# A change to a kernel

A Trainium2 kernel in raw Bass. Each change is traced through the code before it is run; then its result is given, and at the end why.

## The inputs

From the reference program:

~~~python
D_MODEL = 1024
BATCH = 1
SEQ = 1024
DEPTH = 2
HEAD_DIM = 64
BRANCH_WIDTH = D_MODEL
A_Q_HEADS = BRANCH_WIDTH // HEAD_DIM
A_KV_HEADS = 2
A_WINDOW = 128
B_Q_HEADS = BRANCH_WIDTH // HEAD_DIM
B_KV_HEADS = 4
B_PAIRS = ((128, 1), (512, 4), (2048, 16))
N_GROUPS = len(B_PAIRS)
BLOCK = 128
ROT_DIM = HEAD_DIM // 4
ROPE_THETA = 500000.0
EPS = 1e-6
N_MIXERS = 2
N_A = (DEPTH + 1) // 2
N_B = DEPTH // 2
A_COLS = (A_Q_HEADS + 2 * A_KV_HEADS) * HEAD_DIM + BRANCH_WIDTH
B_GROUP_COLS = (B_Q_HEADS + 2 * B_KV_HEADS) * HEAD_DIM
B_COLS = N_GROUPS * B_GROUP_COLS + BRANCH_WIDTH
SCALE = HEAD_DIM ** -0.5
GRID_W = 64
CTX_LEN = 256
N_HEADS = 8
KV_HEADS = 2
GROUP = N_HEADS // KV_HEADS
HEAD_DIM_2 = D_MODEL // N_HEADS
Q_DIM = N_HEADS * HEAD_DIM_2
KV_DIM = KV_HEADS * HEAD_DIM_2
AXIS_DIM = HEAD_DIM_2 // 2
AXIS_PAIRS = AXIS_DIM // 2
ROPE_THETA_2 = 10000.0
Q_BLOCK = 128
ATTN_SCALE = 1.0 / math.sqrt(HEAD_DIM_2)
POOL_WINDOWS = (2, 4, 8, 16)
D_FF = 2816
CONV_W = 3
def setup_inputs(seed=0):
    out = dict(first_inputs(seed))
    for name, value in second_inputs(seed + 1).items():
        if name != "x":
            out[name + "_2"] = value
    return out
def setup_inputs(seed=0):
    import zlib
    import numpy as np
    out = dict(_drawn_inputs(seed))
    spreads = {}
    factors = {'norm_a': 8.0,
     'q_gain_a': 8.0,
     'k_gain_a': 8.0,
     'sinks_a': 8.0,
     'norm_b': 8.0,
     'q_gain_b': 8.0,
     'k_gain_b': 8.0,
     'g_pre_mix_2': 30.28,
     'g_post_ffn_2': 23.6,
     'g_q_2': 64.0,
     'g_k_2': 64.0,
     'b_pool_2': 200.0,
     'pool_scale_2': 200.0,
     'conv_b_2': 200.0,
     'c_2': 2.736,
     'ctx_2': 8.0,
     'c_ctx_2': 8.0,
     'b_mod_2': 8.0,
     'g_post_mix_2': 50.023,
     'g_pre_ffn_2': 8.0,
     'w_qkv_2': 8.0,
     'w_o_2': 8.0,
     'w_pool_2': 8.0,
     'w_up_2': 2.721,
     'conv_w_2': 2.99,
     'w_down_2': 2.721}
    for name, (base, spread) in spreads.items():
        noise = np.random.default_rng([zlib.crc32(name.encode()), seed]).standard_normal(out[name].shape)
        drawn = base * np.exp(spread * noise) if base else spread * noise
        out[name] = __import__('jax').numpy.asarray(drawn.astype(out[name].dtype))
    for name, factor in factors.items():
        out[name] = (out[name] * factor).astype(out[name].dtype)
    return out
~~~

## The kernel

This version passes the check below. Parts that the changes do not touch are left out, as marked.

~~~python
from contextlib import ExitStack
import numpy as np
import concourse.bass as bass
from concourse import mybir
F32 = mybir.dt.float32
F32R = mybir.dt.float32r
ALU = mybir.AluOpType
ACT = mybir.ActivationFunctionType
AX_X = mybir.AxisListType.X
P = 128
D = 1024
KT = D // P
TILES = 8
# ... lines 14 to 32 left out
        self.sem, self.base = ctx.enter_context(nc.semaphore(name)), 0
        Count.made.append(self)
    def at(self, n):
        return self.base + n
    def passed(self, n):
        self.base += n
class Core:
    def __init__(self, nc, ctx):
# ... lines 41 to 56 left out
        self.turned = Count(nc, ctx, "turned")
        self.turned_used = Count(nc, ctx, "turned_used")
        self.shifted = Count(nc, ctx, "shifted")
# ... lines 60 to 83 left out
        self.links_act = Count(nc, ctx, "links_act")
# ... lines 85 to 87 left out
        self.ready0 = Count(nc, ctx, "ready0")
        self.ready1 = Count(nc, ctx, "ready1")
# ... lines 90 to 106 left out
        self.loads = Count(nc, ctx, "loads")
# ... lines 108 to 111 left out
        self.x_new = Count(nc, ctx, "x_new")
# ... lines 113 to 156 left out
        self.constants = Count(nc, ctx, "constants")
        self.x_kept = Count(nc, ctx, "x_kept")
# ... lines 159 to 186 left out
    def __init__(self, core, st, w, chunk0=0, at=None):
        self.core, self.w, self.chunk0, self.cw = core, w, chunk0, w.shape[3]
# ... lines 189 to 203 left out
        core, KH = self.core, KT // self.HALVES
# ... lines 205 to 218 left out
        core = self.core
# ... lines 220 to 230 left out
def project(core, T, tokens_of, mtiles, weights, chunks, dest, add=False, side=None, store=None, silu=False, unsplit=None, old=None):
# ... lines 232 to 252 left out
    with ExitStack() as st:
        if side:
            side.buffers(st)
        with nc.Block() as block:
            @block.sync
            def _(sp):
# ... lines 259 to 264 left out
                def stores(c):
                    for m in range(mtiles):
                        used, each, n = taken_by(m)
                        sp.wait_ge(used.sem, used.at((c + 1) * each + n + 1))
                        sp.dma_start(store(m, c), dest(m, c)).then_inc(core.loads.sem, 16)
# ... lines 270 to 278 left out
                if store:
                    stores(chunks - 1)
                    sp.wait_ge(core.loads.sem, core.loads.at(16 * mtiles * chunks + 16))
# ... lines 282 to 322 left out
            def _(dve):
                if even:
                    dve.nop().then_inc(core.acc_used_dve.sem, even)
                if store:
                    dve.nop().then_inc(core.loads.sem, 16)
# ... lines 328 to 333 left out
                def taken(c):
                    if side:
                        side.dve(dve, c)
                    if store:
                        dve.wait_ge(core.loads.sem, core.loads.at(16 * mtiles * c + 16))
# ... lines 339 to 350 left out
            if not add:
                @block.scalar
                def _(act):
# ... lines 354 to 356 left out
                    def taken(c):
                        if store:
                            act.wait_ge(core.loads.sem, core.loads.at(16 * mtiles * c + 16))
# ... lines 360 to 370 left out
    if store:
        core.loads.passed(16 * mtiles * chunks + 16)
# ... lines 373 to 391 left out
    at = (i % 4) * 2 * P + i // 4
# ... lines 393 to 395 left out
        self.core, self.source = core, source
    def buffers(self, st, tiles):
        core = self.core
# ... lines 399 to 407 left out
        core = self.core
# ... lines 409 to 413 left out
        core, ss, rs = self.core, self.ss[:, s:s + 1], self.rs[:, s:s + 1]
# ... lines 415 to 425 left out
        core = self.core
# ... lines 427 to 431 left out
        core = self.core
# ... lines 433 to 435 left out
def turn(core, tiles, stage, T=None, scale=None, shift=None, plain=None, ahead=None, kept=None):
    nc = core.nc
    pairs = tiles // 2
    with ExitStack() as st:
# ... lines 440 to 442 left out
        with nc.Block() as block:
            def ready(eng, m):
                if shift is not None:
                    eng.wait_ge(core.shifted.sem, core.shifted.at(m + 1))
# ... lines 447 to 462 left out
            def _(pool):
                stage.pool_start(pool)
                with pool.Fori(0, pairs) as i:
                    for s in range(2):
                        stage.pool(pool, i, s, 2 * i + s)
                    for s in range(2):
                        m = 2 * i + s
                        if shift is not None:
                            pool.wait_ge(core.turned_used.sem, core.turned_used.at(2 * m + 6))
                            pool.nop(nofuse=True)
                            pool.tensor_tensor(tmp[:, s], tmp[:, s], bcast(shift, P), ALU.add).then_inc(core.shifted.sem, 1)
# ... lines 474 to 478 left out
            def _(dve):
                dve.nop().then_inc(core.turned_used.sem, 4)
                dve.nop().then_inc(core.staged.sem, 2)
                with dve.Fori(0, pairs) as i:
# ... lines 483 to 487 left out
                    for s in range(2):
                        m = 2 * i + s
                        for b in range(2):
                            dve.wait_ge(core.turned.sem, core.turned.at(2 * m + b + 1))
# ... lines 492 to 507 left out
            def _(pe):
                with pe.Fori(0, pairs) as i:
                    for s in range(2):
                        m = 2 * i + s
                        pe.wait_ge(core.staged.sem, core.staged.at(m + 3))
                        for b in range(2):
# ... lines 514 to 517 left out
                            last.then_inc(core.turned.sem, 1)
            @block.sync
            def _(sp):
                if ahead:
                    ahead.first_loads(sp)
                if kept:
                    sp.dma_start(*kept).then_inc(core.loads.sem, 16)
                    sp.wait_ge(core.loads.sem, core.loads.at(16))
                stage.sync(sp)
    if kept:
        core.loads.passed(16)
    stage.passed()
    core.staged.passed(tiles + 2)
    core.turned.passed(2 * tiles)
    core.turned_used.passed(2 * tiles + 4)
    core.hi_done.passed(tiles)
    if shift is not None:
        core.shifted.passed(tiles)
# ... lines 536 to 574 left out
def mixer(core, T, w, groups, masks, columns, weights_at, ahead=None, by_fours=None):
# ... lines 576 to 589 left out
    with ExitStack() as st:
# ... lines 591 to 638 left out
                    def at(stage, t=t, i=i):
                        lag = LAG[stage]
                        if isinstance(i, int) and not 0 <= i - lag < ITEMS:
                            return None
                        group = cur if t >= lag else before
                        if group is None:
                            return None
                        return At(i - lag, (t - lag) % TILES, group, u if t >= lag else u - 1)
# ... lines 647 to 670 left out
        with nc.Block() as block:
            @block.sync
            def _(sp):
# ... lines 674 to 714 left out
                for g in groups:
                    sp.dma_start(g.gain, g.gain_dram.partition_broadcast(P)).then_inc(core.loads.sem, 16)
                    sp.dma_start(g.rotary, g.rotary_dram).then_inc(core.loads.sem, 16)
                for mask, dram in masks:
                    sp.dma_start(mask, dram).then_inc(core.loads.sem, 16)
# ... lines 720 to 725 left out
            def _(pool):
# ... lines 727 to 788 left out
                pool.wait_ge(core.loads.sem, core.loads.at(CONSTANTS))
# ... lines 790 to 792 left out
            def _(pe):
                def project_part(a, t, ks):
                    for k in ks:
                        if t == 0:
                            pe.wait_ge(core.split.sem, core.split.at(a.i + k + 1))
                            if by_fours and k == 0 and a.g.dilation != 1:
                                first = a.g.first == UNITS and isinstance(a.unit, int)
                                pe.wait_ge(core.shifted.sem, core.shifted.at(KT if first else 2 * KT))
# ... lines 801 to 808 left out
                def step(pe, at, t, i, u, more):
# ... lines 810 to 857 left out
                    if a and a.g.final:
# ... lines 859 to 864 left out
                        last.then_inc(core.turned.sem, 1)
                walk(pe, step)
            @block.scalar
            def _(act):
# ... lines 869 to 875 left out
                def step(act, at, t, i, u, more):
# ... lines 877 to 922 left out
                    if by_fours and isinstance(u, int) and u in (0, UNITS) and t < KT:
# ... lines 924 to 926 left out
                        act.activation(dst[:, t].rearrange("p (c r) -> p c r", c=4),
                                       src[:, t].bitcast(F32).rearrange("p (r c) -> p c r", c=4), ACT.Copy)\
                           .then_inc(core.shifted.sem, 1)
# ... lines 930 to 936 left out
                    if a and a.g.final:
                        act.wait_ge(core.turned.sem, core.turned.at(a.i - FINAL + 1))
# ... lines 939 to 941 left out
            def _(dve):
# ... lines 943 to 952 left out
                dve.wait_ge(core.loads.sem, core.loads.at(CONSTANTS))
# ... lines 954 to 956 left out
                def step(dve, at, t, i, u, more):
# ... lines 958 to 965 left out
                    if a:
                        dve.wait_ge(core.scores.sem, core.scores.at(a.i + 1))
                        if not (isinstance(a.i, int) and a.i < 4):
                            if isinstance(a.i, int) and a.i < FINAL + 4 or not a.g.final:
                                dve.wait_ge(stored[a.q].sem, stored[a.q].at(4 * (a.i - a.q) + 16))
                            else:
                                dve.wait_ge(core.turned.sem, core.turned.at(a.i - 4 - FINAL + 1))
# ... lines 973 to 982 left out
                        if sinks:
# ... lines 984 to 987 left out
                            dve.tensor_tensor(own, own, sink, ALU.min).then_inc(core.links_act.sem, 1)
                            dve.wait_ge(core.links_act.sem, core.links_act.at(a.i + 1))
# ... lines 990 to 1013 left out
                    if a:
# ... lines 1015 to 1019 left out
                        if a.g.earlier is not None:
# ... lines 1021 to 1024 left out
                            dve.tensor_tensor(least[:, a.par], both[:, 0], both[:, 1], ALU.min).then_inc(core.links_act.sem, 1)
                            dve.wait_ge(core.links_act.sem, core.links_act.at(j + 1))
# ... lines 1027 to 1079 left out
    core.turned.passed(EACH)
    core.turned_used.passed(EACH + 1)
    if NG > 1:
        for c in (core.links_act, core.weights_dve, core.expo, core.hidden, core.weighed, core.earlier_pool, core.folded):
            c.passed(ITEMS - MERGED)
        core.mins.passed(2 * EACH)
    core.loads.passed(CONSTANTS)
    core.links_dve.passed(NG)
    if by_fours:
        core.shifted.passed(2 * KT)
    if sinks:
        for c in (core.mins, core.expo, core.hidden, core.links_act, core.weighed):
# ... lines 1092 to 1098 left out
def latent_attention(core, q, columns, gain, gain_dram, rotary, kT_hi, kT_lo, v, v_low, ahead):
# ... lines 1100 to 1107 left out
    with ExitStack() as st:
# ... lines 1109 to 1126 left out
        with nc.Block() as block:
# ... lines 1128 to 1149 left out
            def _(sp):
                sp.dma_start(gain, gain_dram.partition_broadcast(P)).then_inc(core.constants.sem, 16)
# ... lines 1152 to 1330 left out
            def _(dve):
# ... lines 1332 to 1342 left out
                def query_gain(t):
                    if isinstance(t, int) and t == 0:
                        dve.wait_ge(core.constants.sem, core.constants.at(16))
# ... lines 1346 to 1401 left out
    for c, total_count in ((core.kq_rows, TILES), (core.kq_turned, 2 * TILES), (core.kq_hi, 2 * TILES),
# ... lines 1403 to 1408 left out
                           (core.constants, 16)):
# ... lines 1410 to 1412 left out
EARLY = 4
# ... lines 1414 to 1420 left out
        self.core = core
# ... lines 1422 to 1443 left out
class FeedForward:
# ... lines 1445 to 1447 left out
        self.core, self.combined, self.y, self.w_up, self.w_down = core, combined, y, w_up, w_down
# ... lines 1449 to 1484 left out
        core, combined, cv, stored, final = self.core, self.combined, self.cv, self.stored, self.final
# ... lines 1486 to 1519 left out
        core = self.core
# ... lines 1521 to 1525 left out
        core = self.core
# ... lines 1527 to 1532 left out
    def gpsimd(self, pool):
        core = self.core
        pool.wait_ge(core.x_kept.sem, core.x_kept.at(0))
# ... lines 1536 to 1545 left out
        core = self.core
# ... lines 1547 to 1553 left out
        core = self.core
# ... lines 1555 to 1560 left out
    def scalar(self, act):
        core, gate, val, cv, bank, final, high = self.core, self.gate, self.val, self.cv, self.bank, self.final, self.high
# ... lines 1563 to 1599 left out
        act.wait_ge(core.x_kept.sem, core.x_kept.at(0))
# ... lines 1601 to 1619 left out
        core = self.core
# ... lines 1621 to 1624 left out
        core = self.core
# ... lines 1626 to 1636 left out
    def vector(self, dve):
        core, gate, val, cv, bank, final = self.core, self.gate, self.val, self.cv, self.bank, self.final
# ... lines 1639 to 1675 left out
        dve.wait_ge(core.x_kept.sem, core.x_kept.at(0))
# ... lines 1677 to 1695 left out
        core, nc, hi, lo, combined, final = self.core, self.core.nc, self.hi, self.lo, self.combined, self.final
# ... lines 1697 to 1743 left out
        core = self.core
# ... lines 1745 to 1750 left out
class Residual:
    SLOTS = TILES + 8
    def __init__(self, core, base, top, X, kept, factor_row, scale, shift, ahead):
        self.core, self.X, self.kept, self.combined = core, X, kept, ahead.combined
        self.factor_row, self.scale, self.shift, self.ahead = factor_row, scale, shift, ahead
        at = core.nc.alloc_sbuf_tensor_at
# ... lines 1757 to 1772 left out
    def sync(self, sp):
        core = self.core
        sp.dma_start(self.factor[:], self.factor_row.partition_broadcast(P)).then_inc(core.post_row.sem, 16)
        for m in range(TILES):
            sp.dma_start(self.old[:, m], self.kept[:, m]).then_inc((core.ready0, core.ready1)[m % 2].sem, 16)
            if m == 3:
                self.combined.load(sp, self.ahead.w_up, 0)
            if m % 2:
                sp.wait_ge(core.ready0.sem, core.ready0.at(8 * m + 8))
                sp.wait_ge(core.ready1.sem, core.ready1.at(8 * m + 8))
        for m in range(TILES):
            sp.wait_ge(core.x_new.sem, core.x_new.at(m + 1))
            sp.dma_start(self.kept[:, m], self.X[:, m]).then_inc(core.x_kept.sem, 16)
    def gpsimd(self, pool):
        core, rs = self.core, self.rs
# ... lines 1788 to 1804 left out
    def scalar(self, act):
        core, X, ps = self.core, self.X, self.core.ps
# ... lines 1807 to 1815 left out
        for i in range(self.SLOTS):
            m = self.tile_at(i, 2)
            if m is not None:
                act.wait_ge(core.x_new.sem, core.x_new.at(m + 1))
# ... lines 1820 to 1826 left out
            if m is not None:
                j = m // 2
                act.wait_ge(core.n_turned.sem, core.n_turned.at(m + 1))
                if m == 2:
                    act.wait_ge(core.x_new.sem, core.x_new.at(2))
# ... lines 1832 to 1853 left out
    def vector(self, dve):
        core, X, rs, ps = self.core, self.X, self.rs, self.core.ps
        for i in range(self.SLOTS):
# ... lines 1857 to 1882 left out
            if m is not None:
                if m == 0:
                    dve.wait_ge(core.post_row.sem, core.post_row.at(16))
                y, ready = X[:, m], (core.ready0, core.ready1)[m % 2]
# ... lines 1887 to 1890 left out
                dve.tensor_tensor(y, y, self.old[:, m], ALU.add).then_inc(core.x_new.sem, 1)
# ... lines 1892 to 1906 left out
        core, nc, ps = self.core, self.core.nc, self.core.ps
# ... lines 1908 to 1916 left out
    def passed(self):
        core, n = self.core, TILES
        for c, each in ((core.y_squared, n), (core.y_mean, n), (core.y_rstd, n), (core.y_scaled, n), (core.x_new, n), (core.n_squared, n),
                        (core.n_mean, n), (core.n_rstd, n), (core.n_rows, n), (core.n_turned, n), (core.n_columns, 4 * n),
                        (core.n_columns_dve, 4 * n), (core.n_high, n), (core.n_low, n), (core.combined, 2 * n), (core.combined_high, PAIRS),
                        (core.combined_low, PAIRS), (core.combined_low_dve, PAIRS), (core.x_kept, 16 * n), (core.post_row, 16), (core.ready0, 8 * n), (core.ready1, 8 * n)):
            c.passed(each)
class Final:
    def __init__(self, core, base, X, kept, factor_row, out):
        self.core, self.X, self.kept, self.factor_row, self.out = core, X, kept, factor_row, out
        at = core.nc.alloc_sbuf_tensor_at
# ... lines 1928 to 1931 left out
    def sync_early(self, sp, f):
        core = self.core
# ... lines 1934 to 1936 left out
        if f < TILES:
            sp.dma_start(self.old[:, f], self.kept[:, f]).then_inc((core.ready0 if f < EARLY else core.ready1).sem, 16)
        if f >= FT - EARLY:
            self.store(sp, f - (FT - EARLY))
    def store(self, sp, m):
        core = self.core
        sp.wait_ge(core.x_new.sem, core.x_new.at(m + 1))
        sp.dma_start(self.out[0, m * P:(m + 1) * P, :], self.X[:, m]).then_inc(core.loads.sem, 16)
    def sync(self, sp):
        core = self.core
        for m in range(EARLY, TILES):
            self.store(sp, m)
        sp.wait_ge(core.loads.sem, core.loads.at(16 * TILES))
    def scalar_tile(self, act, m):
        core = self.core
# ... lines 1952 to 1960 left out
    def scalar_early(self, act, f):
        if 8 <= f < 8 + EARLY:
            self.scalar_tile(act, f - 8)
    def scalar(self, act):
        for m in range(EARLY, TILES):
            self.scalar_tile(act, m)
    def gpsimd_tile(self, pool, m):
        core, rs = self.core, self.rs
# ... lines 1969 to 1971 left out
    def gpsimd_early(self, pool, f):
        if 8 <= f < 8 + EARLY:
            self.gpsimd_tile(pool, f - 8)
    def gpsimd(self, pool):
        for m in range(EARLY, TILES):
            self.gpsimd_tile(pool, m)
    def vector_tile(self, dve, m):
        core, y = self.core, self.X[:, m]
        if m == 0:
            dve.wait_ge(core.post_row.sem, core.post_row.at(16))
            dve.wait_ge(core.ready0.sem, core.ready0.at(16 * EARLY))
        if m == EARLY:
            dve.wait_ge(core.ready1.sem, core.ready1.at(16 * (TILES - EARLY)))
# ... lines 1985 to 1987 left out
        dve.tensor_tensor(y, y, self.old[:, m], ALU.add).then_inc(core.x_new.sem, 1)
    def vector_early(self, dve, f):
        if 10 <= f < 10 + EARLY:
            self.vector_tile(dve, f - 10)
    def vector(self, dve):
        for m in range(EARLY, TILES):
# ... lines 1994 to 1996 left out
    def passed(self):
        core, n = self.core, TILES
        for c, each in ((core.y_squared, n), (core.y_mean, n), (core.y_rstd, n), (core.y_scaled, n), (core.x_new, n), (core.post_row, 16),
                        (core.ready0, 8 * n), (core.ready1, 8 * n), (core.loads, 16 * n)):
            c.passed(each)
def copies(core, pairs):
    with core.nc.Block() as block:
        @block.sync
        def _(sp):
            for dst, src in pairs:
                sp.dma_start(dst, src).then_inc(core.loads.sem, 16)
            sp.wait_ge(core.loads.sem, core.loads.at(16 * len(pairs)))
    core.loads.passed(16 * len(pairs))
def turn_vectors(core, packed, cols):
    nc, n = core.nc, packed.shape[0] // P
    with ExitStack() as st:
        rows = core.sb(st, "vector_rows", [P, n, P])
        with nc.Block() as block:
            @block.sync
            def _(sp):
                sp.dma_start(rows[:], packed.rearrange("(n p) c -> p n c", p=P)).then_inc(core.loads.sem, 16)
            @block.tensor
            def _(pe):
                pe.wait_ge(core.loads.sem, core.loads.at(16))
                for i in range(n):
                    last = nc.tensor.transpose(core.ps[:, 0, i * P:(i + 1) * P], rows[:, i], core.ident[:])
                last.then_inc(core.turned.sem, 1)
            @block.vector
            def _(dve):
                dve.wait_ge(core.turned.sem, core.turned.at(1))
                dve.tensor_copy(cols[:], core.ps[:, 0, 0:n * P]).then_inc(core.links_dve.sem, 1)
    core.loads.passed(16)
    core.turned.passed(1)
# ... lines 2030 to 2035 left out
class Modulation:
    CW = 512
    def __init__(self, core, vectors, w, chunk0, chunks, outs, shifts):
        self.core, self.vectors, self.w, self.chunk0, self.chunks = core, vectors, w, chunk0, chunks
# ... lines 2040 to 2044 left out
    def sync(self, sp, c):
        core = self.core
        for j in range(self.half):
            n, sem = c * self.half + j, (core.ready0, core.ready1)[j % 2]
# ... lines 2049 to 2052 left out
    def dve(self, dve, c):
        core, nv, links = self.core, self.nv, self.core.links_dve
        for j in range(self.half):
            n, sem = c * self.half + j, (core.ready0, core.ready1)[j % 2]
# ... lines 2057 to 2067 left out
    def pe(self):
        core, nc = self.core, self.core.nc
# ... lines 2070 to 2076 left out
        last.then_inc(core.turned.sem, 1)
    def dve_end(self, dve):
        core = self.core
        dve.wait_ge(core.turned.sem, core.turned.at(1))
# ... lines 2081 to 2084 left out
    def passed(self):
        core, n = self.core, self.chunks
        for c, count in ((core.ready0, 8 * n), (core.ready1, 8 * n), (core.up_used, n + 2), (core.turned, 1),
# ... lines 2088 to 2097 left out
class Latents:
    SLOTS = ALL_TILES + 3
    def __init__(self, core, st, X, kept, ctx_rows, w, gain_k, tables, tables_dram, kT, v, rows, lines, scales, shifts):
        self.core, self.X, self.kept, self.ctx_rows, self.w, self.gain_k_dram = core, X, kept, ctx_rows, w, gain_k
# ... lines 2102 to 2104 left out
        at, self.ends = core.nc.alloc_sbuf_tensor_at, core.nc.sbuf_base
        self.C = at("context_rows", [P, CTX_TILES, D], F32, offset=self.ends - RKB - 10 * D)
# ... lines 2107 to 2117 left out
        self.k_sq = core.sb(st, "key_squares", [P, KV2 * HD2])
        self.t = [core.sb(st, f"rotation{n}", [P, KV2, 2, HD2 // 4]) for n in range(4)]
        self.row_cols = at("row_columns", [P, 6, KT], F32, offset=self.ends - RKB - 12 * D + 512)
        self.pre = core.sb(st, "pre_gains", [P, 2, KT])
        stats = core.stats
        self.ss, self.rs = stats[:, 0:ALL_TILES], stats[:, ALL_TILES:2 * ALL_TILES]
        self.ksum = stats[:, 2 * ALL_TILES:4 * ALL_TILES].rearrange("p (t g) -> p t g", g=KV2)
        self.krs = stats[:, 4 * ALL_TILES:6 * ALL_TILES].rearrange("p (t g) -> p t g", g=KV2)
    def tile(self, t):
        return t if 0 <= t < ALL_TILES else None
    def source(self, t):
        return self.C[:, t] if t < CTX_TILES else self.X[:, t - CTX_TILES]
    def of(self, t):
        return 0 if t < CTX_TILES else 1
    def halves(self, t):
        return (*half_turned(self.k_rows[:, t % 2], KV2), *turn_tables(self.tables, t - CTX_TILES, KV2))
    def slice_at(self, n):
# ... lines 2135 to 2145 stand in the diff
        for p in range(2, 3 * KT // 2):
            if p < 2 + KT // 2:
                sp.wait_ge(core.split.sem, core.split.at(2 * p - 2))
# ... lines 2149 to 2156 stand in the diff
    def gpsimd(self, pool):
        core, w_hi, w_lo, raw, t4 = self.core, self.w_hi, self.w_lo, self.raw, self.t
        def rstd(t):
            pool.wait_ge(core.y_mean.sem, core.y_mean.at(t + 1))
            pool.nop(nofuse=True)
            pool.tensor_tensor(self.rs[:, t:t + 1], self.rs[:, t:t + 1], core.minus_half[:, 0:1], ALU.pow).then_inc(core.y_rstd.sem, 1)
        def low(n):
            c, k = self.slice_at(n)
            pool.wait_ge(core.high.sem, core.high.at(n + 1))
            pool.nop(nofuse=True)
            pool.tensor_tensor(w_lo[:, c, k], raw[:, (n // 2) % 2, n % 2], w_hi[:, c, k].bitcast(F32), ALU.subtract).then_inc(core.up_lo.sem, 1)
        rstd(0)
        for i in range(self.SLOTS):
            t = self.tile(i + 1)
            if t is not None:
                rstd(t)
            if i < 4:
# ... lines 2174 to 2182 left out
                pool.nop(nofuse=True)
                pool.tensor_tensor(krs, krs, core.minus_half[:, 0:KV2], ALU.pow).then_inc(core.rstd.sem, 1)
                if t >= CTX_TILES:
                    n = t - CTX_TILES
                    a, b, c, sn = self.halves(t)
                    pool.wait_ge(core.staged.sem, core.staged.at(t + 1))
                    pool.nop(nofuse=True)
                    pool.tensor_tensor(t4[2][:], b, c, ALU.mult).then_inc(core.rot_pool.sem, 1)
                    pool.tensor_tensor(t4[3][:], a, sn, ALU.mult).then_inc(core.rot_pool.sem, 1)
                    pool.wait_ge(core.rot_pool.sem, core.rot_pool.at(3 * n + 2))
                    pool.nop(nofuse=True)
                    pool.wait_ge(core.rot_dve.sem, core.rot_dve.at(3 * n + 2))
                    pool.nop(nofuse=True)
                    pool.tensor_tensor(b, t4[2][:], t4[3][:], ALU.add).then_inc(core.rot_pool.sem, 1)
    def scalar(self, act):
        core, ps = self.core, self.core.ps
        def square(t):
            if t == 0:
# ... lines 2201 to 2206 stand in the diff
        def high(n):
            c, k = self.slice_at(n)
            if n % 2 == 0:
                raw = (core.raw0, core.raw1)[(n // 2) % 2]
                act.wait_ge(raw.sem, raw.at(16 * (n // 4) + 16))
            act.activation(self.w_hi[:, c, k], self.raw[:, (n // 2) % 2, n % 2], ACT.Copy).then_inc(core.high.sem, 1)
        square(0)
        for n in range(4):
            high(n)
        square(1)
        for i in range(self.SLOTS):
            t = self.tile(i + 1)
            if t is not None and t > 1:
                square(t)
            t = self.tile(i)
            if t is not None:
                act.wait_ge(core.n_turned.sem, core.n_turned.at(t + 1))
                if t == 0:
                    act.wait_ge(core.x_new.sem, core.x_new.at(2))
# ... lines 2226 to 2236 left out
                act.activation(self.T_hi[:, t % 2], self.tmp[:], ACT.Copy).then_inc(core.hi_done.sem, 1)
            if i == 0:
                for n in range(4, KT):
                    high(n)
            if i < 4:
                for n in range(KT + 4 * i, KT + 4 * i + 4):
                    high(n)
            t = self.tile(i - 1)
            if t is not None:
                act.wait_ge(core.products.sem, core.products.at(t + 1))
                if t >= 2:
                    act.wait_ge(core.kq_turned.sem, core.kq_turned.at(t - 1))
                act.activation(self.k_rows[:, t % 2], ps[:, 4 + t % 2, 0:KV2 * HD2], ACT.Copy).then_inc(core.parts_act.sem, 1)
                act.activation(self.v[:, t], ps[:, 4 + t % 2, KV2 * HD2:], ACT.Copy).then_inc(core.parts_act.sem, 1)
                act.wait_ge(core.parts_act.sem, core.parts_act.at(2 * t + 1))
                if t >= 1:
                    act.wait_ge(core.staged.sem, core.staged.at(t))
                act.activation(self.k_sq[:], self.k_rows[:, t % 2], ACT.Square).then_inc(core.sq.sem, 1)
# ... lines 2255 to 2262 stand in the diff
                if t == 0:
                    act.wait_ge(core.row_vectors.sem, core.row_vectors.at(16))
                    act.wait_ge(core.n_rows.sem, core.n_rows.at(CTX_TILES))
                act.wait_ge(core.kq_turned.sem, core.kq_turned.at(t + 1))
                act.activation(self.kT_hi[:, :, t * P:(t + 1) * P], ps[:, 2 + t % 2, 0:KV2 * P].rearrange("p (g t) -> p g t", t=P), ACT.Copy)\
                   .then_inc(core.kq_hi.sem, 1)
    def vector(self, dve):
        core, ps, t4 = self.core, self.core.ps, self.t
        def normed(t):
            dve.wait_ge(core.y_rstd.sem, core.y_rstd.at(t + 1))
            if t >= 1:
                dve.wait_ge(core.n_turned.sem, core.n_turned.at(t))
            dve.tensor_scalar(self.nrows[:], self.source(t), self.rs[:, t:t + 1], None, ALU.mult).then_inc(core.n_rows.sem, 1)
        def low(n):
            c, k = self.slice_at(n)
            dve.wait_ge(core.high.sem, core.high.at(n + 1))
            dve.tensor_tensor(self.w_lo[:, c, k], self.raw[:, (n // 2) % 2, n % 2], self.w_hi[:, c, k].bitcast(F32), ALU.subtract)\
# ... lines 2280 to 2283 left out
        for n in range(2):
            dve.tensor_tensor(self.pre[:, n], self.pre[:, n], self.rows.gain, ALU.mult).then_inc(core.x_new.sem, 1)
# ... lines 2286 to 2288 left out
        for i in range(self.SLOTS):
            t = self.tile(i)
            if t is not None:
                dve.wait_ge(core.n_turned.sem, core.n_turned.at(t + 1))
                if t == 0:
                    dve.wait_ge(core.x_new.sem, core.x_new.at(2))
# ... lines 2295 to 2299 left out
                if t + 1 < ALL_TILES:
                    normed(t + 1)
                dve.wait_ge(core.hi_done.sem, core.hi_done.at(t + 1))
                dve.tensor_tensor(self.T_lo[:, t % 2], self.tmp[:], self.T_hi[:, t % 2].bitcast(F32), ALU.subtract).then_inc(core.lo_done.sem, 1)
            if i == 0:
                for n in range(4, KT):
                    low(n)
            if i == 1:
                self.rows.vector(dve, self.row_cols)
            if i == 2:
                dve.wait_ge(core.turned.sem, core.turned.at(1))
                dve.tensor_copy(self.lines[:], ps[0:6 * KT, 3, 0:P]).then_inc(core.links_act.sem, 1)
            t = self.tile(i - 1)
            if t is not None:
                k3 = self.k_rows[:, t % 2].rearrange("p (h d) -> p h d", d=HD2)
                sq3 = self.k_sq[:].rearrange("p (h d) -> p h d", d=HD2)
                dve.wait_ge(core.sq.sem, core.sq.at(t + 1))
                dve.reduce_sum(self.ksum[:, t], sq3, axis=AX_X).then_inc(core.sums.sem, 1)
# ... lines 2318 to 2325 stand in the diff
                dve.wait_ge(core.normed.sem, core.normed.at(t + 1))
                if t == 0:
                    dve.wait_ge(core.constants.sem, core.constants.at(32))
                dve.tensor_tensor(self.k_rows[:, t % 2], self.k_sq[:], self.gain_k[:], ALU.mult).then_inc(core.staged.sem, 1)
                if t >= CTX_TILES:
                    n = t - CTX_TILES
                    a, b, c, sn = self.halves(t)
                    dve.wait_ge(core.staged.sem, core.staged.at(t + 1))
                    dve.tensor_tensor(t4[0][:], a, c, ALU.mult).then_inc(core.rot_dve.sem, 1)
                    dve.tensor_tensor(t4[1][:], b, sn, ALU.mult).then_inc(core.rot_dve.sem, 1)
                    dve.wait_ge(core.rot_dve.sem, core.rot_dve.at(3 * n + 2))
                    dve.wait_ge(core.rot_pool.sem, core.rot_pool.at(3 * n + 2))
                    dve.tensor_tensor(a, t4[0][:], t4[1][:], ALU.subtract).then_inc(core.rot_dve.sem, 1)
            t = self.tile(i - 3)
            if t is not None:
                cols = slice(t * P, (t + 1) * P)
                dve.wait_ge(core.kq_hi.sem, core.kq_hi.at(t + 1))
                dve.tensor_tensor(self.kT_lo[:, :, cols], ps[:, 2 + t % 2, 0:KV2 * P].rearrange("p (g t) -> p g t", t=P),
                                  self.kT_hi[:, :, cols].bitcast(F32), ALU.subtract).then_inc(core.kq_out_dve.sem, 1)
    def tensor(self, pe):
        core, nc, ps = self.core, self.core.nc, self.core.ps
# ... lines 2347 to 2357 left out
        for i in range(self.SLOTS):
# ... lines 2359 to 2380 left out
            if i == 2:
                pe.wait_ge(core.shifted.sem, core.shifted.at(11))
                nc.tensor.transpose(ps[0:6 * KT, 3, 0:P], self.row_cols[:].rearrange("p n k -> p (n k)"), core.ident[:])\
                  .then_inc(core.turned.sem, 1)
            t = self.tile(i - 3)
            if t is not None:
                pe.wait_ge(core.staged.sem, core.staged.at(t + 1))
                if t >= CTX_TILES:
                    pe.wait_ge(core.rot_dve.sem, core.rot_dve.at(3 * (t - CTX_TILES) + 3))
                    pe.wait_ge(core.rot_pool.sem, core.rot_pool.at(3 * (t - CTX_TILES) + 3))
                if t >= 2:
                    pe.wait_ge(core.kq_out_dve.sem, core.kq_out_dve.at(t - 1))
                if t == 1:
                    pe.wait_ge(core.links_act.sem, core.links_act.at(1))
                for g in range(KV2):
                    last = nc.tensor.transpose(ps[:, 2 + t % 2, g * P:(g + 1) * P], self.k_rows[:, t % 2, g * HD2:(g + 1) * HD2], core.ident[:])
                last.then_inc(core.kq_turned.sem, 1)
    def passed(self):
        core, n = self.core, ALL_TILES
        for c, each in ((core.y_squared, n), (core.y_mean, n), (core.y_rstd, n), (core.n_rows, n), (core.n_turned, n), (core.n_columns, 4 * n),
                        (core.n_columns_dve, 4 * n), (core.hi_done, n), (core.lo_done, n), (core.raw0, 16 * 6), (core.raw1, 16 * 6),
                        (core.high, 3 * KT), (core.split, KT), (core.up_lo, 2 * KT), (core.products, n), (core.gate, TILES), (core.val, TILES),
# ... lines 2403 to 2410 stand in the diff
        self.core, self.vcol, self.mod, self.pre_ffn = core, vcol, mod, pre_ffn
        self.gain = vcol("g_pre_mix")
    def vector(self, dve, cols):
        core, vcol, mod, pre_ffn = self.core, self.vcol, self.mod, self.pre_ffn
        done = core.shifted
        dve.tensor_tensor(cols[:, 0], vcol("g_post_ffn", 0), mod[0][:, 40:48], ALU.mult).then_inc(done.sem, 1)
        dve.tensor_scalar(cols[:, 1], mod[1][:, 8:16], 1.0, None, ALU.add).then_inc(done.sem, 1)
        for i in range(2):
            dve.tensor_scalar(pre_ffn[i][:], mod[i][:, 32:40], 1.0, None, ALU.add).then_inc(done.sem, 1)
        dve.tensor_tensor(cols[:, 4], vcol("g_post_ffn", 1), mod[1][:, 40:48], ALU.mult).then_inc(done.sem, 1)
        dve.tensor_tensor(cols[:, 5], vcol("g_post_mix", 0), mod[0][:, 16:24], ALU.mult).then_inc(done.sem, 1)
        dve.tensor_copy(cols[:, 2], mod[1][:, 0:8]).then_inc(done.sem, 1)
        dve.tensor_tensor(cols[:, 3], vcol("g_post_mix", 1), mod[1][:, 16:24], ALU.mult).then_inc(done.sem, 1)
        dve.wait_ge(done.sem, done.at(8))
        dve.tensor_tensor(cols[:, 1], cols[:, 1], vcol("g_pre_mix", 1), ALU.mult).then_inc(done.sem, 1)
        for i in range(2):
            dve.tensor_tensor(pre_ffn[i][:], pre_ffn[i][:], vcol("g_pre_ffn", i), ALU.mult).then_inc(done.sem, 1)
class PoolMix:
    SLOTS = TILES + 18
    def __init__(self, core, base, x_at, X, kept, rows, I, scale, shift, ahead):
        self.core, self.X, self.kept, self.rows, self.I = core, X, kept, rows, I
# ... lines 2432 to 2434 left out
        def at(name, shape, dt, offset):
            return core.nc.alloc_sbuf_tensor_at(f"{name}_{core.n}", shape, dt, offset=base + offset)
# ... lines 2437 to 2469 left out
    def tile_at(self, i, lag, early):
        m = i - lag
        return m if 0 <= m < TILES and (lag <= 6 and m < EARLY) == early else None
    def sync_early(self, sp, f):
        core, I = self.core, self.I
        if f == 0:
            sp.wait_ge(core.products.sem, core.products.at(0))
            sp.wait_ge(core.row_vectors.sem, core.row_vectors.at(16))
            sp.dma_start(self.old[:, 0], self.kept[:, 0]).then_inc(core.ready0.sem, 16)
            sp.dma_start(self.f_post[:], self.rows[0].partition_broadcast(P)).then_inc(core.post_row.sem, 16)
        if f == 1:
            sp.dma_start(self.old[:, 1], self.kept[:, 1]).then_inc(core.ready1.sem, 16)
        if f in (2, 3):
            sp.dma_start((self.p_row, self.s_row)[f - 2][:], self.rows[f - 1].partition_broadcast(P)).then_inc(core.pre_rows.sem, 16)
        if f == 4:
            sp.dma_start(self.B_raw[:], I["windows"]).then_inc(core.constants.sem, 16)
        if f == 5:
            sp.dma_start(self.w_raw[:], I["w_pool"]).then_inc(core.constants.sem, 16)
        if f == 6:
            sp.dma_start(self.e_row[:], I["pool_scale"].partition_broadcast(P)).then_inc(core.constants.sem, 16)
            sp.dma_start(self.b_row[P // 2:P // 2 + 1], I["b_pool"].partition_broadcast(1)).then_inc(core.constants.sem, 16)
        if f == 7:
            sp.dma_start(self.f_mix[:], self.rows[3].partition_broadcast(P)).then_inc(core.constants.sem, 16)
        if f in (9, 11):
            m = 2 + (f - 9) // 2
            sp.wait_ge(core.x_new.sem, core.x_new.at(m - 1))
            sp.dma_start(self.old[:, m % 2], self.kept[:, m]).then_inc((core.ready0, core.ready1)[m % 2].sem, 16)
    def sync(self, sp):
        core = self.core
        for m in range(EARLY, TILES):
            sp.wait_ge(core.x_new.sem, core.x_new.at(m - 1))
            sp.dma_start(self.old[:, m % 2], self.kept[:, m]).then_inc((core.ready0, core.ready1)[m % 2].sem, 16)
        for m in range(TILES):
# ... lines 2503 to 2506 left out
            sp.dma_start(self.kept[:, m], self.X[:, m]).then_inc(core.x_kept.sem, 16)
# ... lines 2508 to 2510 left out
    def gpsimd(self, pool):
        for i in range(EARLY, self.SLOTS):
# ... lines 2513 to 2519 left out
    def scalar(self, act):
        for i in range(EARLY, self.SLOTS):
            self.scalar_slot(act, i, False)
    def vector_early(self, dve, f):
        core = self.core
# ... lines 2525 to 2531 left out
    def vector(self, dve):
        for i in range(EARLY, self.SLOTS):
            self.vector_slot(dve, i, False)
    def tensor(self, pe):
        core = self.core
        pe.wait_ge(core.acc_used_act.sem, core.acc_used_act.at(0))
        pe.wait_ge(core.acc_used_dve.sem, core.acc_used_dve.at(0))
        for i in range(EARLY, self.SLOTS):
            self.tensor_slot(pe, i, False)
    def gpsimd_slot(self, pool, i, early):
        core, rs = self.core, self.rs
# ... lines 2543 to 2574 left out
    def scalar_slot(self, act, i, early):
        core, X, ps = self.core, self.X, self.core.ps
# ... lines 2577 to 2592 left out
        if m is not None:
            act.wait_ge(core.x_new.sem, core.x_new.at(m + 1))
# ... lines 2595 to 2654 left out
        if early and i == 4:
            act.wait_ge(core.constants.sem, core.constants.at(16 * 5))
# ... lines 2657 to 2662 left out
    def vector_slot(self, dve, i, early):
        core, X, ps, rs = self.core, self.X, self.core.ps, self.rs
# ... lines 2665 to 2747 left out
        if m is not None:
            dve.wait_ge(core.y_scaled.sem, core.y_scaled.at(m + 1))
            dve.wait_ge((core.ready0, core.ready1)[m % 2].sem, (core.ready0, core.ready1)[m % 2].at(16 * (m // 2) + 16))
            dve.tensor_tensor(X[:, m], X[:, m], self.old[:, m % 2], ALU.add).then_inc(core.x_new.sem, 1)
# ... lines 2752 to 2755 left out
        core, nc, ps, H, L, B = self.core, self.core.nc, self.core.ps, self.H, self.L, self.B
# ... lines 2757 to 2811 left out
    def passed(self):
        core, n = self.core, TILES
        for c, each in ((core.y_squared, n), (core.y_mean, n), (core.y_rstd, n), (core.y_scaled, n), (core.x_new, n),
# ... lines 2815 to 2820 left out
                        (core.post_row, 16), (core.pre_rows, 32), (core.constants, 16 * 5), (core.x_kept, 16 * n), (core.ready0, 8 * n), (core.ready1, 8 * n)):
# ... lines 2822 to 2861 left out
def build(nc, I, out, stop=None):
    with ExitStack() as ctx:
        core = Core(nc, ctx)
        core.ps = ctx.enter_context(nc.psum_tensor("ps", [P, 8, 512], F32))
        core.ident = core.sb(ctx, "identity", [P, P])
        core.ones = core.sb(ctx, "ones", [P, P])
        core.minus_half = core.sb(ctx, "minus_half", [P, 24])
        core.eps = core.sb(ctx, "eps", [P, 1])
# ... lines 2870 to 2876 left out
        core.stats = core.sb(ctx, "statistics", [P, 8 * TILES])
        rows_dram = nc.dram_tensor("row_vectors", (6, D), F32, kind="Internal").ap()
        x_at = nc.sbuf_base
        X = core.sb(ctx, "x", [P, TILES, D])
# ... lines 2881 to 2892 left out
        x_dram = nc.dram_tensor("x_kept", (P, TILES, D), F32, kind="Internal").ap()
        def ended():
            with nc.Block() as block:
                @block.sync
                def _(sp):
                    for m in range(TILES):
                        sp.dma_start(out[0, m * P:(m + 1) * P, :], X[:, m]).then_inc(core.loads.sem, 16)
                    sp.wait_ge(core.loads.sem, core.loads.at(16 * TILES))
# ... lines 2901 to 2926 left out
        def keep_gate(T, w, norm, side, kept=None):
            with ExitStack() as st:
                weights = Weights(core, st, w)
                turn(core, TILES, Stage(core, x_rows(X)), T, scale=norm, ahead=weights, kept=kept)
# ... lines 2931 to 2954 left out
        with ExitStack() as st:
            T_at = nc.sbuf_base
            T = split_columns(st)
            keep_gate(T, I["w_gate_b"], vcol("norm_b"), Modulation(core, [sc[:, 0]], I["w_mod"][1], 0, 8, [mod[1]], vcol("b_mod", 6, 48)),
                      kept=(x_dram, X[:]))
# ... lines 2960 to 3025 left out
def constants():
# ... lines 3027 to 3054 left out
def laid_out(a):
# ... lines 3056 to 3078 left out
    arrays.update(constants())
# ... lines 3080 to 3090 left out
~~~

## The check

Each version is built for the chip and then run in the instruction-level simulator with its race detector on. The run must end, and the outputs must be finite and agree with the reference within bounds. A version can fail by a data race, a semaphore race, a deadlock, NaN or inf, wrong values, a read of memory that it has not written, or a refusal by the build. The simulator fills memory that was never written with NaN and refuses most reads of bytes that still belong to an earlier tile.

## Change 1, to the kernel above

~~~diff
--- before.py
+++ after.py
@@ -2135,11 +2135,12 @@
         return (2, 0, 1)[n // KT], n % KT
     def sync(self, sp):
         core = self.core
-        sp.dma_start(self.C[:], self.ctx_rows).then_inc(core.loads.sem, 16)
+        sp.dma_start(self.C[:, 0], self.ctx_rows[:, 0]).then_inc(core.loads.sem, 16)
         def load(p):
             c, k = self.slice_at(2 * p)
             sp.dma_start(self.raw[:, p % 2], self.w[c][:, k:k + 2]).then_inc((core.raw0, core.raw1)[p % 2].sem, 16)
         load(0)
+        sp.dma_start(self.C[:, 1], self.ctx_rows[:, 1]).then_inc(core.ready0.sem, 16)
         load(1)
         sp.dma_start(self.gain_k[:], self.gain_k_dram.partition_broadcast(P)).then_inc(core.constants.sem, 16)
         sp.dma_start(self.tables[:], self.tables_dram).then_inc(core.constants.sem, 16)
@@ -2149,8 +2150,8 @@
             else:
                 sp.wait_ge(core.up_lo.sem, core.up_lo.at(2 * p - 2 - KT))
             load(p)
-            if p == 4:
-                sp.dma_start(self.kept, self.X[:]).then_inc(core.x_kept.sem, 16)
+        for m in range(TILES):
+            sp.dma_start(self.kept[:, m], self.X[:, m]).then_inc(core.x_kept.sem, 16)
         sp.wait_ge(core.links_act.sem, core.links_act.at(1))
         sp.dma_start(self.lines_dram.rearrange("n (k p) -> (n k) p", p=P), self.lines[:]).then_inc(core.row_vectors.sem, 16)
         sp.wait_ge(core.row_vectors.sem, core.row_vectors.at(16))
@@ -2201,6 +2202,8 @@
                 act.wait_ge(core.loads.sem, core.loads.at(16))
             else:
                 act.wait_ge(core.y_squared.sem, core.y_squared.at(t))
+            if t == 1:
+                act.wait_ge(core.ready0.sem, core.ready0.at(16))
             act.activation(self.junk[:], self.source(t), ACT.Square, accum_out=self.ss[:, t:t + 1]).then_inc(core.y_squared.sem, 1)
             act.wait_ge(core.y_squared.sem, core.y_squared.at(t + 1))
             act.activation(self.rs[:, t:t + 1], self.ss[:, t:t + 1], ACT.Identity, scale=1.0 / D, bias=core.eps[:]).then_inc(core.y_mean.sem, 1)
@@ -2255,8 +2258,7 @@
                 if t >= CTX_TILES:
                     m = t - CTX_TILES
                     act.wait_ge(core.val.sem, core.val.at(m + 1))
-                    if m == 0:
-                        act.wait_ge(core.x_kept.sem, core.x_kept.at(16))
+                    act.wait_ge(core.x_kept.sem, core.x_kept.at(16 * m + 16))
                     act.activation(self.X[:, m, 512:D], ps[:, 7, :], ACT.Copy).then_inc(core.acc_used_act.sem, 1)
             t = self.tile(i - 3)
             if t is not None:
@@ -2318,8 +2320,7 @@
                 if t >= CTX_TILES:
                     m = t - CTX_TILES
                     dve.wait_ge(core.gate.sem, core.gate.at(m + 1))
-                    if m == 0:
-                        dve.wait_ge(core.x_kept.sem, core.x_kept.at(16))
+                    dve.wait_ge(core.x_kept.sem, core.x_kept.at(16 * m + 16))
                     dve.tensor_copy(self.X[:, m, 0:512], ps[:, 6, :]).then_inc(core.acc_used_dve.sem, 1)
                 dve.wait_ge(core.rstd.sem, core.rstd.at(t + 1))
                 dve.tensor_tensor(sq3, k3, bcast(self.krs[:, t], HD2), ALU.mult).then_inc(core.normed.sem, 1)
@@ -2403,8 +2404,8 @@
                         (core.parts_act, 2 * n), (core.acc_used_dve, TILES), (core.acc_used_act, TILES), (core.sq, n), (core.sums, n),
                         (core.links_pool, n), (core.rstd, n), (core.normed, n), (core.staged, n), (core.rot_dve, 3 * TILES),
                         (core.rot_pool, 3 * TILES), (core.kq_turned, n), (core.kq_hi, n), (core.kq_out_dve, n), (core.links_dve, 2),
-                        (core.x_new, 2), (core.links_act, 1), (core.turned, 1), (core.shifted, 11), (core.constants, 32), (core.loads, 16),
-                        (core.x_kept, 16)):
+                        (core.x_new, 2), (core.links_act, 1), (core.turned, 1), (core.shifted, 11), (core.constants, 32), (core.loads, 16), (core.ready0, 16),
+                        (core.x_kept, 16 * TILES)):
             c.passed(each)
 class RowVectors:
     def __init__(self, core, vcol, mod, pre_ffn):
~~~

### Trace

1. The diff, in order.
- `sync`, first hunk: the single load of `C[:]` on `loads` becomes `C[:, 0]` on `loads` (16) and, after `load(0)`, `C[:, 1]` on `ready0` (16).
- `sync`, second hunk: the single `X[:]` to `kept` DMA at `p == 4` goes. After the weight loop come eight DMAs `kept[:, m] <- X[:, m]`, each adding 16 to `x_kept`.
- `scalar.square`: `if t == 1` adds a wait on `ready0` at 16.
- `scalar`, X overwrite: one wait at 16 for m = 0 becomes a wait at `16 * m + 16` for every m, before writing `X[:, m, 512:D]` from PSUM bank 7.
- `vector`, X overwrite: the same for `X[:, m, 0:512]` from bank 6.
- `passed`: adds `(core.ready0, 16)`; `x_kept` goes from 16 to `16 * TILES` = 128.

2. Context tile 0. `square(0)` waits `loads.at(16)` and reads `source(0)` = `C[:, 0]`. One DMA feeds `loads`, so 16 means it has landed in full. `passed` still moves `loads` by 16.

3. Context tile 1. Does every reader come after the second load? ScalarE reaches `square(1)`: the `else` branch waits `y_squared.at(1)`, then the new line waits `ready0.at(16)`, then it reads `C[:, 1]`. VectorE reads it in `normed(1)`, which waits `y_rstd.at(2)`. Pool raises that after `y_mean.at(2)`, and ScalarE raises that after the square of tile 1. The chain reaches `ready0`, so this read is covered on both engines.

4. Is `ready0` free here? The earlier user printed, `Modulation`, moves its base in its own `passed`. In the printed parts of `Latents` only this DMA raises it, once, and the new tuple moves the base by 16. The count is consistent. Raw loads use `raw0` and `raw1`, not `ready0`.

5. Shapes. `C` is `[P, CTX_TILES, D]`, so `C[:, 0]` and `C[:, 1]` are `[P, D]`. Context tiles are t = 0 and 1, since `C` holds `t < CTX_TILES` with 256 context rows over 128. `X[:, m]` and `kept[:, m]` are `[128, 1024]` each; `Residual` uses the same pair of forms. Nothing illegal for SP DMAs.

6. Does moving the X stores behind the weight loop make a cycle? The loop is p = 2 to 11. At p = 2 it waits `split.at(2)`; at p = 5, `split.at(8)`; at p = 6, `up_lo.at(2)`; at p = 11, `up_lo.at(12)`. The twelfth Pool low is n = 8 + 11 = 19, whose high is made in ScalarE slot i = 2 (n = 16..19). The first `x_kept` wait on VectorE is at t = 2 in the `tile(i - 1)` part, slot i = 3. ScalarE's highs for n = 20..23 at i = 3 stand before its own per-tile parts, and need load 11, which is issued on the strength of slot 2. So SP gets through the loop without any instruction that sits behind `x_kept`.

7. The later SP work: `links_act.at(1)` is raised by VectorE in slot i = 2, before its first `x_kept` wait. ScalarE's wait on `row_vectors` for t = 0 in slot 3 needs that SP DMA, which SP can issue after the eight stores; the stores themselves wait for nothing in this block. No deadlock is found.

8. Now the eight stores. SP runs
`for m in range(TILES): sp.dma_start(self.kept[:, m], self.X[:, m]).then_inc(core.x_kept.sem, 16)`
with no wait between them. All eight can be in flight together, each posting its 16 as parts from separate DMA engines.

9. What does the consumer's wait need? For m = 0, VectorE waits `x_kept` at 16 and then overwrites `X[:, 0, 0:512]`. Can 16 be reached without store 0 having finished? Let 12 of store 0's engines be done (12) and 4 engines already past their shares of store 1 (4). The total is 16, while four shares of `X[:, 0]` are still being read. A middle trip, m = 3: the threshold 64 can be filled with 60 from stores 0 to 3 and 4 from store 4. Last trip, m = 7: the threshold 128 is the whole sum, so that one is exact. Seven of eight waits on each of two engines are ambiguous.

10. Does queue order help, as all eight come from SP? The Trainium skill's page on DMA says completion is not FIFO per issuing engine, and that two DMAs in flight sharing one semaphore let a wait for an intermediate multiple pass on the later one's early completions; it asks for one semaphore per in-flight slot. Both DMAs here spread over 128 partitions, so k = 16 and nothing binds store 0's sixteen engines together.

11. Could something else order store m before store m + 1 is issued? The only SP waits near it are `up_lo.at(12)` before the loop, and `links_act.at(1)` after it. Neither concerns `x_kept`. Consumers' waits do not hold SP back. Nothing closes it.

12. Contrast with the other stores to `kept`. `Residual.sync` puts eight DMAs on `x_kept`, but the printed waiters use `x_kept.at(0)` after `passed` has moved the base by `16 * n`, so they need the full sum. Its loads of `old` alternate `ready0` and `ready1`, with a wait on both after every pair. The printed pass-by-pass use there is of full sums or one DMA at a time per semaphore; the changed waits for m = 0 to 6 are neither. The old version had a single DMA and, on each of the two engines, a single wait at 16, which was exact.

13. The consequence in memory is a store that reads `X[:, m]` while ScalarE or VectorE writes it. That is a data conflict too, but its source is that the wait can be met by increments of a different DMA.

14. End of block: ScalarE and VectorE at m = 7 both wait for 128, so all stores have landed before `passed` moves the base by 128. Totals agree, and later blocks inherit no stray increment.

15. Weighing: the context split closes through `ready0.at(16)`, the reordering has no cycle, and the totals match. The intermediate waits on `x_kept`, with eight unordered DMAs raising it, stay open from the first one on. Whether the conflict on X's bytes would be named first is less certain; the ambiguous wait exists whatever the timing. The forecast is a semaphore race on `x_kept`.

Verdict before the run: it fails with a semaphore race (chance of passing: 5 in 100).

### Result

The version failed with a semaphore race.

~~~text
SemaphoreRace: Activation (I-21495) waits for semaphore $215 x_kept >= 16, which can be met by SP (I-21155) (incremented it to 16) and also by SP (I-21162) (incremented it to 128): on hardware the wait may pass after either.
~~~

## Trying a fix

Steps 8 and 9 found it: ScalarE's wait `x_kept >= 16` (I-21495) can be met by the first store (SP I-21155) or with help from the last (SP I-21162, to 128). SP must see store m landed before issuing store m + 1, making all sixteen waits exact.

~~~diff
--- before.py
+++ after.py
@@ -2152,4 +2152,6 @@
             load(p)
         for m in range(TILES):
+            if m:
+                sp.wait_ge(core.x_kept.sem, core.x_kept.at(16 * m))
             sp.dma_start(self.kept[:, m], self.X[:, m]).then_inc(core.x_kept.sem, 16)
         sp.wait_ge(core.links_act.sem, core.links_act.at(1))
~~~

With one store in flight, every increment beyond `16 * m + 16` is ordered after the increments that the consumer's wait counts, so no wait is ambiguous. The stores depend on no consumer, hence the new SP waits add no cycle, and the total stays 128. The remaining risk is a fault hidden behind the first one, such as an unprinted use of `ready0` or of the bytes of `C[:, 1]`; nothing printed points to either. Chance of passing: 90 in 100.

The patched version passed the check.

The pass confirms that the waits on `x_kept` are now exact and that the added SP waits cause no deadlock in the simulator; the patched version was not run on a chip. The patch cures the fault. It gives up the overlap among the eight stores, and SP reaches its `links_act` wait only after seven have landed. A semaphore per store would keep that overlap, at the price of more counts.

## Why change 1 failed

The deciding rule is on the Trainium skill's DMA page: completion is not FIFO per issuing engine, and DMAs in flight that share a semaphore can satisfy each other's waits. Before the change, one DMA of all of `X[:]` raised `x_kept`, so 16 was its full count.

By that page a chip could be harmed: ScalarE or VectorE may overwrite X before its store has read it, leaving wrong rows in `kept` (not run).

The trace in hindsight. The forecast was right, and steps 8 to 11 decided it. Seven of the eight thresholds (16 to 112) were ambiguous on each of two engines, and 128 was exact.

Step 6 is false in one phrase: the highs for n = 20..23 "stand before its own per-tile parts". In slot 3 they follow `square(t)` and the `tile(i)` part, and precede the `tile(i - 1)` part that holds the `x_kept` wait and the `tile(i - 3)` part. Its conclusion survives.

Steps 6 and 7 pass over left-out lines of the tensor and Pool streams. The patched version keeps the split context load and the place of the stores behind the weight loop, so its pass supports steps 2 to 7 in the simulator, save for that phrase. The memory conflict of step 13 has the same cause and is gone there.

To carry over. When one DMA is split into several on one semaphore, check every wait below the full sum: such a wait is exact only if every increment that it does not count is ordered after the wait, or after the increments that it does count. Two ways to get there are to have the issuer wait for each awaited part before it issues the next, or to give each separately awaited part its own semaphore.
